# A change to a kernel

A Trainium2 kernel in Tile. Each change is traced through the code before it is run; then its result is given, and at the end why.

## The inputs

From the reference program:

~~~python
D_MODEL = 1024
BATCH = 1
SEQ = 128
DEPTH = 2
DEC_BATCH = 1
DEC_SEQ = 256
PAST_LEN = 128
GRID_W = 64
HEAD_DIM = 64
RWKV_HEADS = 4
NAT_HEADS = 4
HGRN_HEADS = 4
SWA_HEADS = 4
SWA_KV_HEADS = 2
RWKV_W = RWKV_HEADS * HEAD_DIM
NAT_W = NAT_HEADS * HEAD_DIM
HGRN_W = HGRN_HEADS * HEAD_DIM
SWA_W = SWA_HEADS * HEAD_DIM
SWA_KV_W = SWA_KV_HEADS * HEAD_DIM
D_MIX = RWKV_W + NAT_W + HGRN_W + SWA_W
RWKV_LORA_RANK = 64
RWKV_GATE_RANK = 128
RWKV_DECAY_SCALE = 0.6065306597126334
RWKV_LN_EPS = 64e-5
NAT_KH = 8
NAT_KW = 16
NAT_QCOLS = 16
NAT_KCOLS = 32
HGRN_CHUNK = 64
SWA_WINDOW = 128
SWA_BLOCK = 128
CTX_QBLOCK = 128
ROPE_BASE = 10000.0
FFN_HIDDEN = 4 * D_MODEL
NORM_EPS = 1e-6
MASK_VALUE = -1e30
N_MOD = 6
ATTN_SCALE = HEAD_DIM ** -0.5
D_IN = 3 * RWKV_W + RWKV_GATE_RANK + 4 * RWKV_LORA_RANK + 3 * NAT_W + 5 * HGRN_W + SWA_W + 2 * SWA_KV_W
kernel_name = 'hybrid_rwkv7_nat_hgrn2_swa_dit_step'
_first_inputs = setup_inputs
_narrow_inputs = setup_inputs
~~~

The reference program's inputs, by name, type and shape:

~~~text
x_prompt: float32 [1, 128, 1024]
x_sample: float32 [1, 256, 1024]
cache_nat_kv: float32 [1, 2, 2, 128, 4, 64]
cache_swa_kv: float32 [1, 2, 2, 128, 2, 64]
state_rwkv: float32 [1, 2, 2, 4, 64, 64]
state_hgrn: float32 [1, 2, 2, 4, 64, 64]
c: float32 [1, 1024]
c_ctx: float32 [1024]
norm_g: float32 [2, 4, 1024]
mod_w: float32 [2, 1024, 6144]
mod_b: float32 [2, 6144]
w_in: float32 [2, 1024, 3712]
w_out: float32 [2, 1024, 1024]
rw_mu_rkv: float32 [2, 2, 3, 256]
rw_mu_lora: float32 [2, 2, 2, 64]
rw_w0: float32 [2, 2, 256]
rw_w2: float32 [2, 2, 64, 256]
rw_a0: float32 [2, 2, 256]
rw_a2: float32 [2, 2, 64, 256]
rw_g2: float32 [2, 128, 256]
rw_kk: float32 [2, 256]
rw_ka: float32 [2, 256]
rw_rk: float32 [2, 4, 64]
rw_lnx_w: float32 [2, 256]
rw_lnx_b: float32 [2, 256]
nat_rpb: float32 [2, 4, 15, 31]
hg_lb_logits: float32 [2, 2, 256]
hg_norm: float32 [2, 256]
swa_sink: float32 [2, 4]
ffn_w1: float32 [2, 1024, 4096]
ffn_w2: float32 [2, 4096, 1024]
~~~

## The kernel

This version passes the check below. Parts that the changes do not touch are left out, as marked.

~~~python
from contextlib import ExitStack
import numpy as np
import concourse.bacc as bacc
import concourse.bass as bass
import concourse.tile as tile
from concourse import mybir
from concourse.bass_utils import run_bass_kernel_spmd
F32 = mybir.dt.float32
F32R = mybir.dt.float32r
U8 = mybir.dt.uint8
AF = mybir.ActivationFunctionType
ALU = mybir.AluOpType
AX = mybir.AxisListType
PSUM = bass.MemoryType.PSUM
DRAM = bass.MemoryType.DRAM
L = 2
D = 1024
T = 384
DECAY = 0.6065306597126334
NEG = -1e30
LEVELS = (64, 32, 16, 8, 4, 2, 1)
MASKS = (8, 4, 2, 1, 0)
P_MU, P_ML, P_W0, P_A0, P_KK, P_KA, P_RK, P_LW, P_LB, P_HN, P_HL, P_SK = (
    0, 12, 14, 18, 22, 24, 26, 28, 30, 32, 34, 42)
NP_ = 46
C_ID, C_BO, C_MK, C_ROT, C_COS, C_SIN, C_RS, C_HS, C_SG = (
    0, 128, 256, 384, 512, 768, 1024, 1408, 1792)
NC_ = 1793
def _constants():
# ... lines 30 to 52 left out
    c[:, C_HS:C_HS + T] = (n % 128 != 0)[None, :]
    win = np.zeros((128, 2, 384), np.float32)
    for qt in range(2):
        ok = np.abs(tok[None, :] - (i[:, None] + qt * 128)) <= 128
        win[:, qt, :256] = np.where(ok, 0.0, NEG)
    m = np.zeros((128, len(MASKS), 128), np.float32)
    m[:, -1] = np.eye(128)
    for j, h in enumerate(MASKS[:-1]):
        m[:, j] = (i[:, None] // (2 * h) == i[None, :] // (2 * h)) & (i[:, None] // h != i[None, :] // h)
    return c, m, win
def _heads(base, hs):
    return np.concatenate([np.arange(base + 64 * h, base + 64 * h + 64) for h in hs])
def _win_units():
    ar = np.arange
    units = [ar(n, n + 128) for n in range(0, 1920, 128)]
    units += [_heads(3200, (0, 2)), _heads(3200, (1, 3)), ar(3456, 3584), ar(3584, 3712), ar(1920, 2048), ar(2048, 2176)]
    units += [np.concatenate([_heads(2688, (h,)), _heads(2944, (h,))]) for h in range(4)]
    units += [ar(n, n + 128) for n in (2176, 2304, 2432, 2560)]
    return units
U_R, U_NQ, U_NV, U_SQ, U_SKV, U_HQ, U_F, U_HI, U_HG = 0, 9, 13, 15, 17, 19, 21, 25, 27
def _pack_win(w):
    out = np.empty((29, 128, 1024), np.float32)
    wk = w.reshape(8, 128, -1)
    for n, c in enumerate(_win_units()):
        out[n] = wk[:, :, c].transpose(1, 0, 2).reshape(128, 1024)
    return out
# ... lines 79 to 93 left out
def _pack_bias(rpb):
    out = np.zeros((128, 4, 2, 384), np.float32)
    q = np.arange(256)
    k = np.arange(256)
    dr = (k // 64)[None, :] - (q // 64)[:, None] + 7
    dc = np.clip((k % 64)[None, :] - (q % 64)[:, None], -15, 15) + 15
    ws = np.clip(q % 64 - 8, 0, 48)[:, None]
    ok = ((k % 64)[None, :] >= ws) & ((k % 64)[None, :] < ws + 16)
    for h in range(4):
        b = np.where(ok, rpb[h][dr, dc], np.float32(NEG))
        out[:, h, :, :256] = b.reshape(2, 128, 256).transpose(1, 0, 2)
    return out
def host_inputs(**inp):
    a = {k: np.asarray(v) for k, v in inp.items()}
    c, m, win = _constants()
    d = {
        "x": np.concatenate([a["x_prompt"][0], a["x_sample"][0]], 0),
        "cc": np.stack([a["c_ctx"].reshape(8, 128).T, a["c"][0].reshape(8, 128).T], 2).reshape(128, 16),
        "cst": c, "lvm": m.reshape(128, -1), "swm": win,
        "modw": a["mod_w"],
        "gmb": np.concatenate([a["norm_g"].reshape(L, 32, 128), a["mod_b"].reshape(L, 48, 128)], 1).transpose(2, 0, 1),
        "win": np.stack([_pack_win(a["w_in"][l]) for l in range(L)]),
        "wout": a["w_out"],
        "w1": a["ffn_w1"].reshape(L, 8, 128, 32, 128).transpose(0, 3, 2, 1, 4).reshape(L, 32, 128, 1024),
        "w2": a["ffn_w2"],
        "prm": np.stack([_pack_params(a, l) for l in range(L)]),
        "lora": np.concatenate([
            np.concatenate([a["rw_w2"], a["rw_a2"]], 2).transpose(0, 2, 1, 3).reshape(L, 128, 512),
# ... lines 122 to 126 left out
    }
    return {k: np.ascontiguousarray(v) for k, v in d.items()}
SHAPES = {
    "x": (T, D), "cc": (128, 16), "cst": (128, NC_), "lvm": (128, len(MASKS) * 128), "swm": (128, 2, 384),
    "modw": (L, D, 6 * D), "gmb": (128, L, 80),
    "win": (L, 29, 128, 1024), "wout": (L, D, D), "w1": (L, 32, 128, 1024), "w2": (L, 4 * D, D),
    "prm": (L, 128, NP_), "lora": (L, 128, 768), "nbias": (L, 128, 4, 2, 384),
    "cnat": (L, 2, 128, 256), "cswa": (L, 2, 128, 128),
    "srw": (L, 2, 4, 64, 64), "shg": (L, 2, 4, 64, 64),
}
OUTS = {
    "y": (T, D), "nat": (L, 2, 128, 256), "swa": (L, 2, 128, 128),
    "rwo": (L, 2, 4, 64, 64), "hgo": (L, 2, 4, 64, 64),
}
MIX = (5120, 12544, 15584)
P = {'wq': [8, 1, 4], 'hp': (0, 400), 'np': 3, 'we': 1, 'dp': [], 'ka': 0, 'kk': [], 'pw': '', 'lm': 'VVP', 'ld': 'VP', 'mf': 6.5, 'pq': [0], 'na': 2, 'nb': 2, 'pe': 'VAVA', 'xw': 4, 'fo': 28, 'wt': 4, 'xs': 2, 'mo': 60, 'mr': 7.5, 'rw': (1.4, 1.4), 'ao': (80, 100), 'ar': (1.7, 1.4), 'so': (120, 120), 'sr': (1.4, 1.7), 'ho': (0, 0), 'hr': (0.8, 0.9), 'hl': (4, 4), 'lv': (2.0, 2.0), 'ul': (1, 1), 'rw0': 1.4, 'ao0': 80, 'ar0': 1.7, 'so0': 100, 'sr0': 1.4, 'ho0': 0, 'hr0': 0.9, 'hl0': 6, 'lv0': 4.0, 'ul0': 2, 'rw1': 1.4, 'ao1': 100, 'ar1': 1.7, 'so1': 120, 'sr1': 1.7, 'ho1': 0, 'hr1': 0.9, 'hl1': 4, 'lv1': 2.0, 'ul1': 3}
def par(name, l):
    return P.get(f"{name}{l}", P[name][l])
class Nil:
    calls = 0
    part = 0
    def __getattr__(self, name):
        return self
    def __getitem__(self, i):
        return self
    def __call__(self, *a, **k):
        Nil.calls += 1
        return self
    def __enter__(self):
        return self
    def __exit__(self, *a):
        return False
class Arena:
    def __init__(self, tiles, widths, places=None):
        self.tiles, self.widths, self.places, self.items = tiles, widths, places, []
        self.cut = None
    def get(self, cols, top=False):
        cols = (cols + 31) // 32 * 32
        n = len(self.items)
        self.items.append([Nil.calls, None, cols, Nil.part, top])
        return Buf(self, n, *(self.places[n] if self.places else (0, 0)))
    def place(self):
        it = np.array([i[:4] for i in self.items])
        top = [i[4] for i in self.items]
        ends = np.cumsum(self.widths)
        starts = ends - self.widths
        life = it[:, 1] - it[:, 0]
        best, out = None, None
        for key in (-it[:, 2] * life, -it[:, 2], -life, it[:, 0], -it[:, 2] * np.sqrt(life)):
            for cap in (1000, 300, 100, 30, 0):
                cost, at = self.attempt(it, top, starts, ends, np.argsort(key, kind="stable"), cap)
                if at is not None and (best is None or cost < best):
                    best, out = cost, at
        if out is None:
            raise MemoryError(f"{sum(self.widths)} columns are too few")
        self.cost = best
        k = np.searchsorted(ends, out, side="right")
        return [(int(i), int(o - starts[i])) for i, o in zip(k, out)]
    def attempt(self, it, top, starts, ends, order, cap):
        at, done, cost = np.zeros(len(it), int), [], 0.0
        for n in order:
            a, b, c, part = it[n]
            d = np.array(done, int)
            lo, hi = at[d], at[d] + it[d, 2]
            far = np.maximum(it[d, 0] - b, a - it[d, 1])
            far = np.where((it[d, 3] != part) & (far > 0), far / P["xs"], far)
            cand = np.unique(np.concatenate([starts, ends - c, hi, lo - c]))
            k = np.minimum(np.searchsorted(ends, cand, side="right"), len(ends) - 1)
            if self.cut is not None and b > self.cut:
                cand, k = cand[k > 0], k[k > 0]
            cand = cand[(cand >= starts[k]) & (cand + c <= ends[k]) & (cand >= 0)]
            if not len(cand):
                return None, None
            if len(d):
                meet = (cand[:, None] < hi) & (cand[:, None] + c > lo)
                gap = np.where(meet, np.minimum(far, cap + 1), cap + 1).min(1)
            else:
# ... lines 204 to 207 left out
            at[n] = fit[-1] if top[n] else fit[0]
            done.append(n)
            if len(d):
                m = (at[n] < hi) & (at[n] + c > lo)
                cost += np.exp(-far[m] / 60.0).sum()
        return cost, at
class Buf:
    def __init__(self, arena, n, tile, lo):
        self.arena, self.n, self.tile, self.lo = arena, n, arena.tiles[tile], lo
    def free(self):
        self.arena.items[self.n][1] = Nil.calls
    def ap(self, *dims):
        n = int(np.prod(dims))
        t = self.tile[:, self.lo:self.lo + n]
        if len(dims) == 1:
            return t
        names = "abcde"[:len(dims)]
        kw = {n_: d for n_, d in zip(names[1:], dims[1:])}
        return t.rearrange(f"p ({' '.join(names)}) -> p {' '.join(names)}", **kw)
class Builder:
    def __init__(self, nc, tc, pools, io, dbg=None, places=None):
        self.places, self.arenas = places, []
        self.nc, self.tc, self.io, self.dbg = nc, tc, io, dbg
        self.pools = pools
        self.nunit = 0
        self.ready = []
        self.xs, self.xw, self.ntail = P['xw'], 4, 4
        self.wsets = {n: [(pools[n], n)] for n in ("ws", "wh", "wl")}
        self.turn = {n: 0 for n in self.wsets}
        self.low = (nc.vector, nc.vector, nc.gpsimd)
        self.phase, self.side = None, ExitStack()
    def pm(self):
        return self.pools["pm"].tile([128, 512], F32, name="pm", tag="pm")
    def pr(self):
        return self.pools["pr"].tile([128, 512], F32, name="pr", tag="pr")
    def pd(self):
        return self.pools["pd"].tile([128, 512], F32, name="pd", tag="pd")
    def pw(self, which):
        return self.pm() if self.win_left or str(which) not in P["pw"] else self.pd()
    def sums(self, kinds):
        self.kinds = kinds
        a = [self.bank(k) for k in kinds]
        return [a[0:2], a[2:4], a[4:6]]
    def bank(self, kind):
        return {"r": self.pr, "m": self.pm, "d": self.pd}[kind]()
    def tt(self, out, a, b, op=ALU.mult, eng=None):
        (eng or self.nc.vector).tensor_tensor(out, a, b, op=op)
    def stt(self, out, a, s, b, op0=ALU.mult, op1=ALU.mult):
        self.nc.vector.scalar_tensor_tensor(out, a, s, b, op0=op0, op1=op1)
    def ts(self, out, a, s1, s2=None, op0=ALU.mult, op1=ALU.bypass, eng=None):
        (eng or self.nc.vector).tensor_scalar(out, a, s1, s2, op0=op0, op1=op1)
    def act(self, out, a, fn, **kw):
        self.nc.scalar.activation(out, a, fn, **kw)
    def cp(self, out, a):
        self.nc.scalar.copy(out, a)
    def mm(self, out, l, r, start=True, stop=True):
        self.nc.tensor.matmul(out, l, r, start=start, stop=stop)
    def tr(self, out, a, k=128):
        self.nc.tensor.transpose(out, a, self.ident[:k, :k])
    def sigmoid_(self, e):
        self.act(e, e, AF.Ln, bias=1.0)
        self.act(e, e, AF.Exp, scale=-1.0)
    def split(self, h, l, x, l_eng=None):
        self.cp(h, x)
        self.tt(l, x, h.bitcast(F32), ALU.subtract, l_eng)
    def tap(self, name, ap, shape):
        if self.dbg is not None:
            d = self.nc.dram_tensor("dbg_" + name, shape, F32, kind="ExternalOutput").ap()
            self.nc.sync.dma_start(d, ap)
            self.dbg.append("dbg_" + name)
    def slot(self, name, dt):
        turns = self.wsets[name]
        pool, tag = turns[self.turn[name] % len(turns)]
        self.turn[name] += 1
        return pool.tile([128, 1024], dt, name=tag, tag=tag)
    def unit(self, src):
        if self.ready:
            return self.ready.pop(0)
        st = self.slot("ws", F32)
        self.nc.sync.dma_start(st, src)
        h, lo = self.slot("wh", F32R), self.slot("wl", F32R)
        self.nunit += 1
        self.split(h, lo, st, self.low[self.nunit % len(self.low)])
        return h, lo
    def prepare(self, srcs):
        assert not self.ready
        self.ready = [u for u in [self.unit(src) for src in srcs]]
    def close(self):
        if self.phase is not None:
            self.phase.close()
        self.phase = None
        self.static_slots()
    def static_slots(self):
        for n in self.wsets:
            self.wsets[n] = [(self.pools[n], n)]
    def pool(self, name, bufs, side="left"):
        return (self.phase if side == "left" else self.side).enter_context(
            self.tc.tile_pool(name=name, bufs=bufs, side=side, reuse_waits="tile"))
    def arena(self, tiles, widths):
        n = len(self.arenas)
        self.arenas.append(Arena(tiles, widths, self.places[n] if self.places else None))
        return self.arenas[-1]
    def open_mix(self):
        self.close()
        self.side.close()
        self.phase = ExitStack()
        tiles = [self.pool(f"m{i}", 1, "left" if i else "right").tile([128, w], F32, name=f"mix{i}") for i, w in enumerate(MIX)]
        self.mixing = self.arena(tiles, MIX)
        self.low = [{"V": self.nc.vector, "P": self.nc.gpsimd}[x] for x in P["lm"]]
        self.fl = lambda cols, hold=False: self.mixing.get(cols)
        self.rw = lambda cols, hold=False: self.mixing.get(cols, True)
    def open_x(self):
        if self.arenas:
            self.mixing.cut = Nil.calls
        self.side.close()
        a = self.pool("dx", 1, "right")
        self.x = [a.tile([128, D], F32, name=f"x{t}") for t in range(3)]
        self.gate = a.tile([128, 2, D], F32, name="gate")
    def open_dense(self):
        self.close()
        self.phase = ExitStack()
        self.low = [{"V": self.nc.vector, "P": self.nc.gpsimd}[x] for x in P["ld"]]
        n = MIX[1] - 4 * 4 * T
        a = self.pool("da", 1)
        self.fy = self.pool("db", 1)
        self.tmp = self.arena([a.tile([128, n], F32, name="tmp")], [n]).get
        p = self.pools
        for n, k, order in (("ws", self.xs, (0, 1)), ("wh", self.xw, (0, 1, 1)), ("wl", self.xw, (0, 1, 1))):
            q = self.pool("d" + n, k)
            self.wsets[n] = [((p[n], n), (q, "d" + n))[o] for o in order]
    def setup(self):
        nc, io, p = self.nc, self.io, self.pools
        nc.scalar.preload_act_table_set("natural_log_exp_and_others")
        c1 = p["c1"]
        cc = c1.tile([128, 8, 2], F32, name="cc")
        nc.sync.dma_start(cc, io["cc"].rearrange("p (k s) -> p k s", s=2))
        self.cst = cst = c1.tile([128, NC_], F32, name="cst")
        nc.scalar.dma_start(cst[:, 0:128], io["cst"][:, 0:128])
        self.ident = cst[:, C_ID:C_ID + 128]
        self.bo = cst[:, C_BO:C_BO + 128]
        self.eps = c1.tile([128, 3], F32, name="eps")
        nc.vector.memset(self.eps[:, 0:1], 1e-6)
        nc.vector.memset(self.eps[:, 1:2], 64e-5)
        st = c1.tile([128, 8, 32], F32, name="cstat")
        nc.gpsimd.memset(st, 0.0)
        e = c1.tile([128, 8, 2], F32, name="silu")
# ... lines 354 to 357 left out
        self.rows = [c1.tile([128, 512], F32, name=f"rows{i}") for i in range(2)]
        self.gmb = c1.tile([128, L, 80], F32, name="gmb")
# ... lines 360 to 362 left out
    def start(self):
        nc = self.nc
        self.load_x()
        acc = self.sums("rrrmmm")
        def out(q):
            for t in range(3):
                self.norm_out(t, q, acc[t][q], self.mods[0, 1], self.mods[0, 0], self.h)
        a = self.mod_sums(0, 1, 0)
        for t in range(3):
            self.norm_in(t, self.x[t], acc[t])
        b = self.mod_sums(0, 0, 0)
        self.mod_turn(0, 1, 0, a)
        a = self.mod_sums(0, 1, 1)
        self.mod_turn(0, 0, 0, b)
        self.low = [nc.vector]
        b = self.mod_sums(0, 0, 1)
        out(0)
        self.mod_turn(0, 1, 1, a)
        self.mod_turn(0, 0, 1, b)
        out(1)
        self.lvm = self.pools["c1"].tile([128, len(MASKS), 128], U8, name="lvm")
        b = self.tmp(len(MASKS) * 128)
        late = self.mods[0, 0][:, 0, 7:8]
        for dst, src in ((self.cst[:, 128:NC_], self.io["cst"][:, 128:NC_]), (b.ap(len(MASKS) * 128), self.io["lvm"])):
            nc.gpsimd.tensor_copy(dst[:, 0:1], late)
            nc.scalar.dma_start(dst, src)
        nc.gpsimd.tensor_copy(self.lvm, b.ap(len(MASKS), 128))
        b.free()
    def layer_params(self, l):
        nc, io, p = self.nc, self.io, self.pools
        self.prm = p["prm"].tile([128, NP_], F32, name="prm", tag="prm")
        nc.scalar.dma_start(self.prm, io["prm"][l])
        self.lora = p["prm"].tile([128, 768], F32, name="lora", tag="lora")
        nc.scalar.dma_start(self.lora, io["lora"][l])
        self.neg = p["prm"].tile([128, 32], F32, name="neg", tag="neg")
        self.ts(self.neg[:, 0:22], self.prm[:, P_MU:P_MU + 22], -1.0)
        self.ts(self.neg[:, 22:24], self.prm[:, P_KA:P_KA + 2], -1.0, 1.0, ALU.mult, ALU.add)
        return self.prm
    def mod_chunk(self, l, ch):
        for hf in range(2):
            yield from self.mod_half(l, ch, hf)
    def mod_half(self, l, ch, hf):
        ps = self.mod_sums(l, ch, hf)
        yield 1.9
        self.mod_turn(l, ch, hf, ps)
        yield 0.9
    def mod_sums(self, l, ch, hf):
        ps = self.pd()
        c0 = ch * 1024 + hf * 512
        for u in range(4):
            w = self.slot("ws", F32)
            self.nc.sync.dma_start(w, self.io["modw"][l, u * 256:u * 256 + 256, c0:c0 + 512].rearrange("(k p) n -> p k n", p=128))
            for k in range(2):
                n = u * 2 + k
                q = n % 4 * 32
                self.mm(ps[q:q + 32], self.cstat[:, n], w[:, k * 512:k * 512 + 512], n < 4, n >= 4)
        return ps
# ... lines 420 to 434 left out
    def mod_tile(self, l, ch):
        return self.pools["c1"].tile([128, 2, 8], F32, name=f"mod{l}{ch}")
    def mod_bias(self, l, ch):
        return self.gmb[:, l, 32 + ch * 8:40 + ch * 8].unsqueeze(1).broadcast_to([128, 2, 8])
    def mod_gain(self, l, ch, ks):
        if ch % 3:
            g = self.mods[l, ch][:, :, ks]
            gain = self.gmb[:, l, {1: 0, 2: 8, 4: 16, 5: 24}[ch]:][:, ks].unsqueeze(1).broadcast_to([128, 2, ks.stop - ks.start])
            if ch in (1, 4):
                self.stt(g, g, 1.0, gain, ALU.add, ALU.mult)
            else:
                self.tt(g, g, gain)
    def mod_done(self, l, ch):
        if ch in (2, 5):
            ps = self.pd()
            self.tr(ps[0:16, 0:128], self.mods[l, ch].rearrange("p s k -> p (s k)"))
            r = self.pools["mt"].tile([16, 128], F32, name="grow", tag="grow")
            self.cp(r, ps[0:16, 0:128])
            self.gates[l, ch] = self.pools["dram"].tile([16, 128], F32, name="gates", tag="gates")
            self.nc.gpsimd.dma_start(self.gates[l, ch], r)
    def spread_gate(self, l, ch):
        d = self.gates[l, ch].rearrange("(s k) n -> s (k n)", s=2)
        for st in range(2):
            self.nc.sync.dma_start(self.gate[:, st], d[st:st + 1].broadcast_to([128, 1024]))
    def rstd(self, out, ss, scale, eps):
        self.act(out, ss, AF.Ln, scale=scale, bias=self.eps[:, eps:eps + 1])
        self.act(out, out, AF.Exp, scale=-0.5)
    def prenorm(self, t, xt, G, M, h):
        ps = [self.bank(k) for k in self.kinds[2 * t:2 * t + 2]]
        self.norm_in(t, xt, ps)
        for q in range(2):
            self.norm_out(t, q, ps[q], G, M, h)
    def norm_in(self, t, xt, ps):
        nb, sb = self.tmp(1024), self.tmp(8)
        s, n = sb.ap(8), nb.ap(1024)
        self.act(n, xt, AF.Square, accum_out=s[:, 0:1])
        self.rstd(s[:, 1:2], s[:, 0:1], 1.0 / D, 0)
        self.ts(n[:, 0:512], xt[:, 0:512], s[:, 1:2])
        self.act(n[:, 512:1024], xt[:, 512:1024], AF.Identity, scale=s[:, 1:2])
        for k in range(8):
            self.tr(ps[k // 4][:, k % 4 * 128:k % 4 * 128 + 128], n[:, k * 128:k * 128 + 128])
        nb.free()
        sb.free()
    def norm_out(self, t, q, ps, G, M, h):
# ... lines 479 to 481 left out
        for j in range(4):
            k = q * 4 + j
            c = slice(j * 128, j * 128 + 128)
            if P["pe"][j] == "A":
                self.act(h32[:, j], ps[:, c], AF.Identity, scale=G[:, st, k:k + 1], bias=M[:, st, k:k + 1])
            else:
                self.ts(h32[:, j], ps[:, c], G[:, st, k:k + 1], M[:, st, k:k + 1], ALU.mult, ALU.add)
        sl = (slice(None), slice(q * 4, q * 4 + 4), slice(t * 128, t * 128 + 128))
        self.split(h[0][sl], h[1][sl], h32, self.nc.gpsimd if q in P["pq"] else None)
        hb.free()
    def postnorm(self, t, xt, acc, gate):
# ... lines 493 to 507 left out
    def h_pair(self):
        p = self.pools["h"]
        return (p.tile([128, 8, T], F32R, name="hh", tag="hh"), p.tile([128, 8, T], F32R, name="hl", tag="hl"))
    def fm(self, src, h):
        wh, wl = self.unit(src)
        ps = self.pd()
        o = ps[:, 0:T]
        for k in range(8):
            c = slice(k * 128, k * 128 + 128)
            self.mm(o, wh[:, c], h[0][:, k], k == 0, False)
            self.mm(o, wh[:, c], h[1][:, k], False, False)
            self.mm(o, wl[:, c], h[0][:, k], False, k == 7)
        return o
    def fm_first(self, srcs, h, halves=False):
        w = [self.unit(src) for src in srcs]
        ps = [self.pd(), self.pd()]
        order = ([(slice(0, T), range(4)), (slice(0, T), range(4, 8))] if halves else
                 [(slice(0, 256), range(8)), (slice(256, T), range(8))])
        for c, ks in order:
            for (wh, wl), o in zip(w, ps):
                for k in ks:
                    f = slice(k * 128, k * 128 + 128)
                    self.mm(o[:, c], wh[:, f], h[0][:, k, c], k == 0, False)
                    self.mm(o[:, c], wh[:, f], h[1][:, k, c], False, False)
                    self.mm(o[:, c], wl[:, f], h[0][:, k, c], False, k == 7)
        return [o[:, 0:T] for o in ps]
    def win(self, l, n, h):
        o = self.fm(self.io["win"][l, n], h)
        self.win_done()
        return o
    def tm(self, l, n, h, out):
        o = self.win(l, n, h)
        b = self.fl(T)
        f = b.ap(T)
        self.cp(f, o)
        ps = self.pm()[:, 0:T]
        for t in range(3):
            self.tr(ps[:, t * 128:t * 128 + 128], f[:, t * 128:t * 128 + 128])
        self.cp(out, ps.rearrange("q (t n) -> q t n", t=3))
        b.free()
    def rows_product(self, acc, yh, yl, w, first, last, tiles=(0, 1, 2)):
        wh, wl = w
        for t in tiles:
            tk = slice(t * 128, t * 128 + 128)
            for y, ws in ((yh, (wh, wl)), (yl, (wh,))):
                for wi in ws:
                    for hf in range(2):
                        self.mm(acc[t][hf], y[:, tk], wi[:, hf * 512:hf * 512 + 512],
                                first and y is yh and wi is wh, last and y is yl)
    def rwkv_in(self, l, h):
        self.raw = [self.rw(3 * T, True), self.rw(3 * T, True), self.rw(2 * T, True)]
        first = dict(zip((7, 8), self.fm_first([self.io["win"][l, U_R + n] for n in (7, 8)], h, l == 0)))
        for n in (7, 8, 0, 2, 4, 1, 3, 5):
            if n in first:
                o = first[n]
                self.win_done()
            else:
                o = self.win(l, U_R + n, h)
            dst = self.raw[n % 2].ap(3, T)[:, n // 2] if n < 6 else self.raw[2].ap(2, T)[:, n - 7]
            self.cp(dst, o)
            yield 3.9
        o = self.win(l, U_R + 6, h)
        self.gsb = self.rw(T, True)
        g = self.gsb.ap(T)
        self.act(g, o, AF.Exp, scale=-1.0)
        self.sigmoid_(g)
        yield 3.9
    def rwkv(self, l):
        nc, io, prm, neg = self.nc, self.io, self.prm, self.neg
        lora = self.lora
        wal = []
        for d in range(2):
            x = self.raw[2].ap(2, T)[:, d]
            db = self.rw(T + 1)
            dd = db.ap(T + 1)
            self.tt(dd[:, 1:T], x[:, 0:T - 1], x[:, 1:T], ALU.subtract)
            wb = self.rw(T, True)
            w = wb.ap(T)
            ml = P_ML + d
            if d == 0:
                self.ts(dd[:, 0:129:128], x[:, 0:129:128], -1.0)
                self.stt(w, dd[:, 0:T], prm[:, ml:ml + 1], x, ALU.mult, ALU.add)
            else:
                self.nc.vector.tensor_copy(dd[:, 128:385:256], x[:, 127:384:256])
                self.stt(w[:, ::-1], dd[:, 1:T + 1], neg[:, 12 + d:13 + d], x, ALU.mult, ALU.add)
            db.free()
            e = w[0:64]
            self.act(e, e, AF.Exp, scale=-2.0)
            self.sigmoid_(e)
            self.ts(e, e, 2.0, -1.0, ALU.mult, ALU.add)
            wal.append(wb)
            yield 1.5
        self.raw[2].free()
        pcb = self.rw(32, True)
        pc = pcb.ap(2, 4, 4)
        bonus, ops, self.steps = [], [[], []], {}
        for d in range(2):
            for p in range(2):
                if d == 0:
                    bonus.append(self.rw(T, True))
                ops[p].append(dict())
            yield from self.both(*(self.rwkv_unit(l, p, d, self.raw[p], wal[d], bonus[p], pc[:, p], ops[p][d])
                                   for p in range(2)), lag=par("ul", l))
            wal[d].free()
        Gb = self.rw(2 * 24 * 128, True)
        G = Gb.ap(2, 24, 128)
        for p in range(2):
            for d in range(2):
                yield from self.rwkv_products(G[:, :, (p * 2 + d) * 6:(p * 2 + d) * 6 + 6], ops[p][d])
        s0b = self.rw(512, True)
        s0 = s0b.ap(2, 256)[0:64]
        for d in range(2):
            nc.scalar.dma_start(s0[:, d].rearrange("v (h k) -> v h k", h=4), io["srw"][l, d].rearrange("h v k -> v h k"))
        yield from self.rwkv_inverse(G)
        ys = yield from self.both(*(self.rwkv_chain(l, p, G[:, :, p * 12:p * 12 + 12].rearrange("q e (d i) n -> q e d i n", d=2),
                                                    pc[:, p], *([o[n] for o in ops[p]] for n in ("RR", "SAV", "KT")), s0)
                                    for p in range(2)))
        for p in range(2):
            for o in ops[p]:
                for n in ("RR", "SAV", "KT"):
                    o[n].free()
        Gb.free()
        pcb.free()
        s0b.free()
        for p in range(2):
            yield from self.rwkv_post(p, ys[p], bonus[p])
        self.gsb.free()
    def rwkv_unit(self, l, p, d, xb, walb, bonus, pc, keep):
        nc, prm, neg = self.nc, self.prm, self.neg
        lora = self.lora
        u = d * 2 + p
# ... lines 639 to 642 left out
        c0 = d * 256 + p * 128
        zw = self.pr()[:, 0:T]
        self.mm(zw, lora[0:64, c0:c0 + 128], wal[0:64])
        za = self.pr()[:, 0:T]
        self.mm(za, lora[64:128, c0:c0 + 128], wal[64:128])
        self.act(sg, zw, AF.Exp, scale=-1.0, bias=neg[:, 14 + u:15 + u])
# ... lines 649 to 683 left out
        kk = kkb.ap(T)
# ... lines 685 to 709 left out
        KK = KKb.ap(3, 256)
# ... lines 711 to 740 left out
        ps = self.pr()
        for t in range(3):
            self.tr(ps[:, t * 128:t * 128 + 128], v[:, t * 128:t * 128 + 128])
        src = ps[:, 0:T].rearrange("q (t h n) -> q h t n", h=2, n=64)
# ... lines 745 to 760 left out
        for par in range(2):
# ... lines 762 to 770 left out
    def rwkv_inverse(self, G4):
        nc = self.nc
        dr = self.pools["dram"].tile([2, 2, 2, 24, 32, 32], F32, name="inv", tag="inv")
        q = 96
        for par in range(2):
            A = 64 - 64 * par
# ... lines 777 to 780 left out
        X = xb.ap(32, 32)[0:q]
# ... lines 782 to 794 left out
        for par in range(2):
            A = 64 - 64 * par
# ... lines 797 to 801 left out
        for g in range(2):
            gs = slice(g * 12, g * 12 + 12)
            ub = self.rw(2 * T)
            U, V = ub.ap(2, 12, 32)[:, 0], ub.ap(2, 12, 32)[:, 1]
            R = self.pr()[:, 0:T].rearrange("q (n k) -> q n k", k=32)
            for par in range(2):
                A = 64 - 64 * par
# ... lines 809 to 815 left out
            Z = self.pr()[:, 0:T].rearrange("q (n k) -> q n k", k=32)
            for par in range(2):
                A = 64 - 64 * par
# ... lines 819 to 826 left out
    def rwkv_chain(self, l, p, G, pc, RR, SAV, KT, s0):
        nc, io = self.nc, self.io
        stb = self.rw(512)
        S = stb.ap(4, 2, 64)
# ... lines 831 to 838 left out
        Y = yb.ap(2, T)
# ... lines 840 to 844 left out
        for i in range(4):
            par = i % 2
            A = 64 - 64 * par
# ... lines 848 to 931 left out
    def rwkv_post(self, p, yb, bonus):
        prm = self.prm
        Y = yb.ap(2, T)
        y = Y[:, 0]
        self.tt(y, y, Y[:, 1, ::-1], ALU.add)
        ps = self.pr()[:, 0:T]
# ... lines 938 to 941 left out
        ps = self.pr()[:, 0:T]
# ... lines 943 to 954 left out
        yield 4
    def y_block(self, n, src):
        if self.win_left:
            b = self.fl(T, True)
            self.cp(b.ap(T), src)
            self.kept.append((n, b))
        else:
            self.split(self.h[0][:, n], self.h[1][:, n], src)
    def win_done(self):
        self.win_left -= 1
        if not self.win_left:
            for n, b in self.kept:
                self.split(self.h[0][:, n], self.h[1][:, n], b.ap(T), self.nc.gpsimd)
                b.free()
            self.kept = []
    def softmax_pv(self, s, mx, n, q0):
        pass
    def nat_in(self, l, h):
        nc, io = self.nc, self.io
# ... lines 974 to 996 left out
        ps = self.pm()[:, 0:256]
# ... lines 998 to 1008 left out
        nc, io = self.nc, self.io
# ... lines 1010 to 1017 left out
        ps = self.pm()[:, 0:128]
# ... lines 1019 to 1031 left out
        ps = self.pm()[:, 0:128]
# ... lines 1033 to 1042 left out
    def rope(self, out, x):
        ps = self.pm()[:, 0:256]
        self.mm(ps, self.cst[:, C_ROT:C_ROT + 128], x)
        tb = self.fl(256)
        t = tb.ap(256)
        self.tt(t, ps, self.cst[:, C_SIN:C_SIN + 256])
        self.tt(out, x, self.cst[:, C_COS:C_COS + 256])
        self.tt(out, out, t, ALU.add)
        tb.free()
    def attention(self, l, which):
        nc, io, prm = self.nc, self.io, self.prm
# ... lines 1054 to 1130 left out
    def hgrn_lb(self, l):
        prm = self.prm
        t = self.pools["prm"].tile([128, 24], F32, name="lb", tag="lb")
        if l == 0:
# ... lines 1135 to 1143 left out
            sm = self.pools["c1"].tile([128, 2, 4], F32, name="lbsm")
# ... lines 1145 to 1155 left out
    def hgrn_in(self, l, h):
        nc, io = self.nc, self.io
        self.hq = [self.fl(2 * T, True) for _ in range(2)]
        self.hf = [self.fl(2 * T, True) for _ in range(2)]
        self.hv = self.fl(3 * 256, True)
        self.hg = [self.fl(T, True) for _ in range(2)]
        for p in range(2):
            o = self.win(l, U_HQ + p, h)
            tb = self.fl(T)
            t = tb.ap(T)
            self.act(t, o, AF.Exp, scale=-1.0)
            self.sigmoid_(t)
            q = self.hq[p].ap(2, T)
            for j in range(2):
                js = slice(j * 64, j * 64 + 64)
                for i in range(2):
                    self.tt(q[i * 64:i * 64 + 64, j], t[js], o[js])
            tb.free()
            yield 3.9
        for hd in range(4):
            o = self.win(l, U_F + hd, h)
            self.cp(self.hf[hd // 2].ap(2, T)[:, hd % 2], o)
            yield 3.9
        v = self.hv.ap(3, 256)
        for p in range(2):
            self.tm(l, U_HI + p, h, v[:, :, p * 128:p * 128 + 128])
            yield 4.2
        for p in range(2):
            o = self.win(l, U_HG + p, h)
            g = self.hg[p].ap(T)
            self.act(g, o, AF.Exp, scale=-1.0)
            self.sigmoid_(g)
            yield 3.9
    def hgrn(self, l):
        nc, io, prm = self.nc, self.io, self.prm
        self.hgrn_lb(l)
        s0b = self.fl(256, True)
        S0 = s0b.ap(4, 64)
        for d in range(2):
            nc.scalar.dma_start(S0[d * 64:d * 64 + 64], io["shg"][l, d].rearrange("h k v -> k h v"))
        V = self.hv.ap(3, 256)
        yield from self.both(*(self.hgrn_pair(l, p, V, S0) for p in range(2)), lag=par("hl", l))
        s0b.free()
        self.hv.free()
    def hgrn_pair(self, l, p, V, S0):
        nc, io, prm = self.nc, self.io, self.prm
# ... lines 1202 to 1215 left out
        mf, mb = slice(0, 64), slice(64, 128)
# ... lines 1217 to 1302 left out
        SC = scb.ap(2, 2, 64)
        fb = self.fl(128)
        fin = fb.ap(2, 64)
        for j in range(2):
            hd = 2 * p + j
            vs = slice(hd * 64, hd * 64 + 64)
            ps = self.pm()[:, 0:T]
            for c in range(3):
                self.tr(ps[:, c * 128:c * 128 + 128], eb.ap(2, 3, 128)[:, j, c])
            ktb = self.fl(T)
            self.cp(ktb.ap(T), ps)
            pu = self.pm()[:, 0:192].rearrange("q (c v) -> q c v", c=3)
            for c in range(3):
                self.mm(pu[:, c], ktb.ap(3, 128)[:, c], V[:, c, vs])
            self.cp(fin[:, j], pu[:, 0])
            nc.vector.tensor_copy(SC[mf, 0, j], S0[mf, hd])
            nc.vector.tensor_copy(SC[mb, 1, j], S0[mb, hd])
            self.stt(SC[mf, 1, j], S0[mf, hd], pend[mf, j * 3 + 1:j * 3 + 2], pu[mf, 1], ALU.mult, ALU.add)
            self.stt(SC[mb, 0, j], S0[mb, hd], pend[mb, j * 3 + 2:j * 3 + 3], pu[mb, 2], ALU.mult, ALU.add)
            ktb.free()
        for d in range(2):
            nc.scalar.dma_start(io["hgo"][l, d, 2 * p:2 * p + 2].rearrange("h k v -> k h v"), fin[d * 64:d * 64 + 64])
        fb.free()
        pe.free()
        eb.free()
        yield 3
        po = self.pm()[:, 0:T].rearrange("q (c j v) -> q c j v", c=3, j=2)
        for j in range(2):
            hd = 2 * p + j
            vs = slice(hd * 64, hd * 64 + 64)
            for c in range(3):
                cs = slice(c * 128, c * 128 + 128)
                self.mm(po[:, c, j], att[:, j, c], V[:, c, vs], True, c == 0)
                if c:
                    self.mm(po[:, c, j], qe[:, j, cs], SC[:, c - 1, j], False, True)
        ab.free()
        qeb.free()
# ... lines 1340 to 1345 left out
        z = zb.ap(T)
        po6 = po.rearrange("q c j v -> q (c j) v")
        for n in range(6):
            self.act(sq[:, n * 64:n * 64 + 64], po6[:, n], AF.Square, accum_out=ms[:, n:n + 1])
        self.rstd(ms, ms, 1.0 / 64, 0)
        self.tt(sb.ap(6, 64), po6, ms.unsqueeze(2).broadcast_to([128, 6, 64]))
        mb_.free()
        ps = self.pm()[:, 0:T]
        for t in range(3):
            self.tr(ps[:, t * 128:t * 128 + 128], sq[:, t * 128:t * 128 + 128])
        self.stt(z, ps, prm[:, P_HN + p:P_HN + p + 1], self.hg[p].ap(T))
        self.tap(f"yc{p}", z, (128, T))
        self.y_block(4 + p, z)
# ... lines 1359 to 1361 left out
        yield 4
    def merge(self, *gens, then=None):
        clock = [[g[0], i, g[2], g[1], g[3]] if isinstance(g, tuple) else [0.0, i, g, 1.0, 0] for i, g in enumerate(gens)]
        while clock or then:
            if then and not any(c[1] for c in clock):
                clock.append([now, len(gens), then, 1.0, 0])
                then = None
            clock.sort(key=lambda c: (c[0], c[1]))
            c = clock[0]
            now, Nil.part = c[0], c[1]
            try:
                if c[4]:
                    with self.tc.high_priority(offset=c[4]):
                        c[0] += self.step(c[2]) * c[3]
                else:
                    c[0] += self.step(c[2]) * c[3]
            except StopIteration:
                clock.remove(c)
    def step(self, gen):
        return next(gen)
    def both(self, a, b, lag=0):
        live, out, n = [a, b], {}, 0
        while live:
            for g in list(live):
                if g is b and a in live and n < lag:
                    continue
                try:
                    yield next(g)
                except StopIteration as e:
                    out[g] = e.value
                    live.remove(g)
            n += 1
        return out[a], out[b]
    def run(self, gen):
        self.merge(gen)
    def dense_end(self, units, nxt, save, ahead=()):
        w = [self.unit(src) for src, _ in units]
        if nxt is not None and not nxt[1]:
            self.static_slots()
        self.prepare(ahead)
        for t in range(3):
            for i, (src, y) in enumerate(units):
                self.rows_product(self.acc, *y, w[i], False, i == len(units) - 1, (t,))
            self.postnorm(t, self.x[t], self.acc[t], self.gate)
            if save is not None:
                (self.nc.sync if save is self.io["y"] else self.nc.scalar).dma_start(save[t * 128:t * 128 + 128], self.x[t])
            if nxt is not None:
                self.prenorm(t, self.x[t], self.mods[nxt[0], nxt[1] + 1], self.mods[nxt[0], nxt[1]], self.h)
            yield len(units) * 1.3
    def load_x(self):
        for t in range(3):
            self.nc.scalar.dma_start(self.x[t], self.home[t * 128:t * 128 + 128])
    def mix(self, l, extra=()):
        io, nc, h = self.io, self.nc, self.h
        self.open_mix()
        self.layer_params(l)
        self.win_left, self.kept = 29, []
        def attend(which):
            yield from (self.nat_in, self.swa_in)[which](l, h)
            yield from self.attention(l, which)
        def gated():
            yield from self.hgrn_in(l, h)
            yield from self.hgrn(l)
        self.run(self.rwkv_in(l, h))
        p = lambda n: par(n, l)
        self.merge((0, p("rw"), self.rwkv(l), p("hp")), (p("ao"), p("ar"), attend(0), 0), (p("so"), p("sr"), attend(1), 0), (p("ho"), p("hr"), gated(), 0), *extra, then=self.wout_early(l))
        self.open_dense()
    def wout_unit(self, l, n):
        return self.io["wout"][l, n * 128:n * 128 + 128], (self.h[0][:, n], self.h[1][:, n])
    def wout_early(self, l):
        assert not self.win_left and not self.kept
        self.open_x()
        self.load_x()
        self.spread_gate(l, 2)
        self.acc = self.sums("ddmmmr")
        for n in (2, 3, 6, 7, 4, 5):
            s, y = self.wout_unit(l, n)
            self.rows_product(self.acc, *y, self.unit(s), n == 2, False)
            yield 3.9 * P["we"]
    def wout(self, l):
        yield from self.dense_end([self.wout_unit(l, n) for n in (0, 1)], (l, 3), None, [self.io["w1"][l, n] for n in range(P["na"])])
    def ffn(self, l, layers):
        nc, io, h = self.nc, self.io, self.h
        fs = [self.fy.tile([128, 4, T], F32R, name=f"f{i}") for i in range(4)]
        self.acc = self.sums("rrrmmm")
        last = l == layers - 1
        tail = []
        for j in range(33):
            if j < 32:
                if j == 0:
                    first = self.fm_first([io["w1"][l, i] for i in range(2)], h)
                o = first[j] if j < 2 else self.fm(io["w1"][l, j], h)
                rb = self.tmp(T)
                r = rb.ap(T)
                self.act(r, o, AF.Relu)
                self.tt(r, r, r)
                fh, fl = (fs[j // 4 % 2 * 2 + i][:, j % 4] for i in range(2))
                self.split(fh, fl, r, nc.gpsimd if j % 2 else nc.vector)
                rb.free()
                yield 3.9
            if j:
                n = j - 1
                u = (io["w2"][l, n * 128:n * 128 + 128], [fs[n // 4 % 2 * 2 + i][:, n % 4] for i in range(2)])
                if n < 32 - self.ntail:
                    self.rows_product(self.acc, *u[1], self.unit(u[0]), n == 0, False)
                    yield 3.9
                else:
                    tail.append(u)
        self.spread_gate(l, 5)
        save = io["y"] if last else self.pools["dram"].tile([T, D], F32, name="xsave", tag="xsave")
        yield from self.dense_end(tail, None if last else (l + 1, 0), save, [] if last else [io["win"][l + 1, U_R + n] for n in (7, 8)[:P["nb"]]])
        self.home = save
    def build(self, layers=L):
        nc, io = self.nc, self.io
        self.open_x()
        self.open_dense()
        self.home = io["x"]
        self.setup()
        p = self.pools["h"]
        self.h = (p.tile([128, 8, T], F32R, name="hh"), p.tile([128, 8, T], F32R, name="hl"))
        def mod(l, chunks):
            for ch in chunks:
                yield from self.mod_chunk(l, ch)
        def later(chunks):
            for ch in chunks:
                yield from self.mod_chunk(*ch)
        self.start()
        for l in range(layers):
            self.mix(l, [(P["mo"], P["mr"], mod(l, (2, 4, 3)), 0)] if l == 0 else [])
            self.run(self.wout(l))
            chunks = [(l, 5)] if l == layers - 1 else [(l, 5)] + [(l + 1, n) for n in (1, 0, 2, 4, 3)]
            self.merge(self.ffn(l, layers), (P["fo"], P["mf"], later(chunks), 0))
        self.close()
        self.side.close()
def places(layers):
    nil = Nil()
    b = Builder(nil, nil, {n: nil for n in ("c1", "ws", "wh", "wl", "h", "prm", "mt", "pm", "pr", "pd", "dram")},
                {n: nil for n in (*SHAPES, *OUTS)})
    b.build(layers)
    return [a.place() for a in b.arenas]
def program(layers=L, dbg=None):
    nc = bacc.Bacc("TRN2", target_bir_lowering=False, num_devices=1)
    io = {}
    for n, s in SHAPES.items():
        io[n] = nc.dram_tensor(n, s, F32, kind="ExternalInput").ap()
    for n, s in OUTS.items():
        io[n] = nc.dram_tensor(n, s, F32, kind="ExternalOutput").ap()
    with tile.TileContext(nc, schedule_with_timeline_sim=True) as tc:
        with ExitStack() as es:
            pool = lambda n, b, **kw: es.enter_context(tc.tile_pool(name=n, bufs=b, **kw))
            pools = {
                "c1": pool("c1", 1), "ws": pool("ws", 3), "wh": pool("wh", 2), "wl": pool("wl", 2),
                "h": pool("h", 1), "prm": pool("prm", 1), "mt": pool("mt", 1),
                "pm": pool("pm", 6 - P["np"], space=PSUM), "pr": pool("pr", P["np"], space=PSUM), "pd": pool("pd", 2, space=PSUM),
                "dram": pool("dram", 2, space=DRAM),
            }
            Builder(nc, tc, pools, io, dbg, places(layers)).build(layers)
    return nc
def kernel(**inp):
    ins = host_inputs(**inp)
    nc = program()
    r = run_bass_kernel_spmd(nc, [ins], core_ids=[0])
    o = r.results[0]
    y = np.asarray(o["y"])
    return (y[None, 0:128], y[None, 128:384],
            np.asarray(o["nat"]).reshape(1, L, 2, 128, 4, 64), np.asarray(o["swa"]).reshape(1, L, 2, 128, 2, 64),
            np.asarray(o["rwo"])[None], np.asarray(o["hgo"])[None])
~~~

## The check

Each version is built for the chip and then run in the instruction-level simulator with its race detector on. The run must end, and the outputs must be finite and agree with the reference within bounds. A version can fail by a data race, a semaphore race, a deadlock, NaN or inf, wrong values, a read of memory that it has not written, or a refusal by the build. The simulator fills memory that was never written with NaN and refuses most reads of bytes that still belong to an earlier tile. Tile gives a tile its slot at its first write; tiles of one tag take their slots in the order in which the code first writes them, while other ready work may be reordered; a deadlock over slots is found when the kernel is built. The race detector takes semaphore waits and drains, with what follows from them, as order. Queue order serves between TensorE's matmuls and transposes, except in the row-tile case below; on another engine it does not order a compute instruction's write after an earlier compute instruction's read, whatever the distance. It also counts as data races, when nothing orders them, two engines on one PSUM bank and 32-partition quadrant, reads included; two matmuls from different row tiles of one tiling mode into one bank and quadrant; and two Pool instructions in which different Q7 cores both read or both write the same 16 partitions, the cores being counted from each operand's start partition. A wait on an engine's compute instruction covers its earlier compute instructions. Most reads of SBUF or PSUM bytes last written under another tensor's name are refused, padding included.

## Change 1, to the kernel above

~~~diff
--- before.py
+++ after.py
@@ -139,7 +139,7 @@
     "rwo": (L, 2, 4, 64, 64), "hgo": (L, 2, 4, 64, 64),
 }
 MIX = (5120, 12544, 15584)
-P = {'wq': [8, 1, 4], 'hp': (0, 400), 'np': 3, 'we': 1, 'dp': [], 'ka': 0, 'kk': [], 'pw': '', 'lm': 'VVP', 'ld': 'VP', 'mf': 6.5, 'pq': [0], 'na': 2, 'nb': 2, 'pe': 'VAVA', 'xw': 4, 'fo': 28, 'wt': 4, 'xs': 2, 'mo': 60, 'mr': 7.5, 'rw': (1.4, 1.4), 'ao': (80, 100), 'ar': (1.7, 1.4), 'so': (120, 120), 'sr': (1.4, 1.7), 'ho': (0, 0), 'hr': (0.8, 0.9), 'hl': (4, 4), 'lv': (2.0, 2.0), 'ul': (1, 1), 'rw0': 1.4, 'ao0': 80, 'ar0': 1.7, 'so0': 100, 'sr0': 1.4, 'ho0': 0, 'hr0': 0.9, 'hl0': 6, 'lv0': 4.0, 'ul0': 2, 'rw1': 1.4, 'ao1': 100, 'ar1': 1.7, 'so1': 120, 'sr1': 1.7, 'ho1': 0, 'hr1': 0.9, 'hl1': 4, 'lv1': 2.0, 'ul1': 3}
+P = {'wq': [8, 1, 4], 'hp': (0, 400), 'np': 3, 'we': 1, 'dp': [], 'ka': 0, 'kk': [], 'pw': '', 'lm': 'VVP', 'ld': 'VP', 'mf': 12, 'pq': [0], 'na': 2, 'nb': 2, 'pe': 'VAVA', 'xw': 4, 'fo': 28, 'wt': 4, 'xs': 2, 'mo': (60, 40), 'mr': (7.5, 7.5), 'ps': 6.4, 'po': 6, 'rw': (1.4, 1.4), 'ao': (80, 100), 'ar': (1.7, 1.4), 'so': (120, 120), 'sr': (1.4, 1.7), 'ho': (0, 0), 'hr': (0.8, 0.9), 'hl': (4, 4), 'lv': (2.0, 2.0), 'ul': (1, 1), 'rw0': 1.4, 'ao0': 80, 'ar0': 1.7, 'so0': 100, 'sr0': 1.4, 'ho0': 0, 'hr0': 0.9, 'hl0': 6, 'lv0': 4.0, 'ul0': 2, 'rw1': 1.4, 'ao1': 100, 'ar1': 1.7, 'so1': 120, 'sr1': 1.7, 'ho1': 0, 'hr1': 0.9, 'hl1': 4, 'lv1': 2.0, 'ul1': 3}
 def par(name, l):
     return P.get(f"{name}{l}", P[name][l])
 class Nil:
@@ -230,6 +230,7 @@
         self.nc, self.tc, self.io, self.dbg = nc, tc, io, dbg
         self.pools = pools
         self.nunit = 0
+        self.kept_w = {}
         self.ready = []
         self.xs, self.xw, self.ntail = P['xw'], 4, 4
         self.wsets = {n: [(pools[n], n)] for n in ("ws", "wh", "wl")}
@@ -283,12 +284,32 @@
     def unit(self, src):
         if self.ready:
             return self.ready.pop(0)
+        if isinstance(src, tuple):
+            h, lo = self.slot("wh", F32R), self.slot("wl", F32R)
+            self.nc.sync.dma_start(h, src[0])
+            self.nc.sync.dma_start(lo, src[1])
+            return h, lo
         st = self.slot("ws", F32)
         self.nc.sync.dma_start(st, src)
         h, lo = self.slot("wh", F32R), self.slot("wl", F32R)
         self.nunit += 1
         self.split(h, lo, st, self.low[self.nunit % len(self.low)])
         return h, lo
+    def presplit(self, l):
+        for name, n in [("win", U_R + 7), ("win", U_R + 8)] + [("win", n) for n in (0, 2, 4, 1, 3, 5, 6, *range(9, 29))] + [("wout", n) for n in (2, 3, 6, 7, 4, 5, 0, 1)]:
+            w = self.io[name][l, n] if name == "win" else self.io[name][l, n * 128:n * 128 + 128]
+            h, lo = self.unit(w)
+            out = []
+            for i, t in enumerate((h, lo)):
+                d = self.pools["spl"].tile([128, 1024], F32R, name=f"s{name}{n}{i}", tag=f"s{name}{n}{i}")
+                self.nc.sync.dma_start(d, t)
+                out.append(d)
+            self.kept_w[name, l, n] = tuple(out)
+            yield P["ps"]
+    def weight(self, name, l, n):
+        if (name, l, n) in self.kept_w:
+            return self.kept_w[name, l, n]
+        return self.io[name][l, n] if name in ("win", "w1") else self.io[name][l, n * 128:n * 128 + 128]
     def prepare(self, srcs):
         assert not self.ready
         self.ready = [u for u in [self.unit(src) for src in srcs]]
@@ -297,9 +318,11 @@
             self.phase.close()
         self.phase = None
         self.static_slots()
-    def static_slots(self):
+    def static_slots(self, spare=False):
         for n in self.wsets:
-            self.wsets[n] = [(self.pools[n], n)]
+            self.wsets[n] = [(self.pools[n], n)] * 2
+            if spare and n != "ws":
+                self.wsets[n].append((self.pools["ws"], "ws"))
     def pool(self, name, bufs, side="left"):
         return (self.phase if side == "left" else self.side).enter_context(
             self.tc.tile_pool(name=name, bufs=bufs, side=side, reuse_waits="tile"))
@@ -532,7 +555,7 @@
                     self.mm(o[:, c], wl[:, f], h[0][:, k, c], False, k == 7)
         return [o[:, 0:T] for o in ps]
     def win(self, l, n, h):
-        o = self.fm(self.io["win"][l, n], h)
+        o = self.fm(self.weight("win", l, n), h)
         self.win_done()
         return o
     def tm(self, l, n, h, out):
@@ -556,7 +579,7 @@
                                 first and y is yh and wi is wh, last and y is yl)
     def rwkv_in(self, l, h):
         self.raw = [self.rw(3 * T, True), self.rw(3 * T, True), self.rw(2 * T, True)]
-        first = dict(zip((7, 8), self.fm_first([self.io["win"][l, U_R + n] for n in (7, 8)], h, l == 0)))
+        first = dict(zip((7, 8), self.fm_first([self.weight("win", l, U_R + n) for n in (7, 8)], h, l == 0)))
         for n in (7, 8, 0, 2, 4, 1, 3, 5):
             if n in first:
                 o = first[n]
@@ -1397,7 +1420,7 @@
     def dense_end(self, units, nxt, save, ahead=()):
         w = [self.unit(src) for src, _ in units]
         if nxt is not None and not nxt[1]:
-            self.static_slots()
+            self.static_slots(True)
         self.prepare(ahead)
         for t in range(3):
             for i, (src, y) in enumerate(units):
@@ -1422,12 +1445,13 @@
         def gated():
             yield from self.hgrn_in(l, h)
             yield from self.hgrn(l)
+        self.static_slots(l > 0)
         self.run(self.rwkv_in(l, h))
         p = lambda n: par(n, l)
         self.merge((0, p("rw"), self.rwkv(l), p("hp")), (p("ao"), p("ar"), attend(0), 0), (p("so"), p("sr"), attend(1), 0), (p("ho"), p("hr"), gated(), 0), *extra, then=self.wout_early(l))
         self.open_dense()
     def wout_unit(self, l, n):
-        return self.io["wout"][l, n * 128:n * 128 + 128], (self.h[0][:, n], self.h[1][:, n])
+        return self.weight("wout", l, n), (self.h[0][:, n], self.h[1][:, n])
     def wout_early(self, l):
         assert not self.win_left and not self.kept
         self.open_x()
@@ -1469,7 +1493,7 @@
                     tail.append(u)
         self.spread_gate(l, 5)
         save = io["y"] if last else self.pools["dram"].tile([T, D], F32, name="xsave", tag="xsave")
-        yield from self.dense_end(tail, None if last else (l + 1, 0), save, [] if last else [io["win"][l + 1, U_R + n] for n in (7, 8)[:P["nb"]]])
+        yield from self.dense_end(tail, None if last else (l + 1, 0), save, [] if last else [self.weight("win", l + 1, U_R + n) for n in (7, 8)[:P["nb"]]])
         self.home = save
     def build(self, layers=L):
         nc, io = self.nc, self.io
@@ -1487,15 +1511,14 @@
                 yield from self.mod_chunk(*ch)
         self.start()
         for l in range(layers):
-            self.mix(l, [(P["mo"], P["mr"], mod(l, (2, 4, 3)), 0)] if l == 0 else [])
+            self.mix(l, [(par("mo", l), par("mr", l), mod(l, (2, 4, 3, 5)), 0)])
             self.run(self.wout(l))
-            chunks = [(l, 5)] if l == layers - 1 else [(l, 5)] + [(l + 1, n) for n in (1, 0, 2, 4, 3)]
-            self.merge(self.ffn(l, layers), (P["fo"], P["mf"], later(chunks), 0))
+            self.merge(self.ffn(l, layers), *([(P["fo"], P["mf"], later([(l + 1, n) for n in (1, 0)]), 0), (P["po"], 1.0, self.presplit(l + 1), 0)] if l < layers - 1 else []))
         self.close()
         self.side.close()
 def places(layers):
     nil = Nil()
-    b = Builder(nil, nil, {n: nil for n in ("c1", "ws", "wh", "wl", "h", "prm", "mt", "pm", "pr", "pd", "dram")},
+    b = Builder(nil, nil, {n: nil for n in ("c1", "ws", "wh", "wl", "h", "prm", "mt", "pm", "pr", "pd", "dram", "spl")},
                 {n: nil for n in (*SHAPES, *OUTS)})
     b.build(layers)
     return [a.place() for a in b.arenas]
@@ -1513,7 +1536,7 @@
                 "c1": pool("c1", 1), "ws": pool("ws", 3), "wh": pool("wh", 2), "wl": pool("wl", 2),
                 "h": pool("h", 1), "prm": pool("prm", 1), "mt": pool("mt", 1),
                 "pm": pool("pm", 6 - P["np"], space=PSUM), "pr": pool("pr", P["np"], space=PSUM), "pd": pool("pd", 2, space=PSUM),
-                "dram": pool("dram", 2, space=DRAM),
+                "dram": pool("dram", 2, space=DRAM), "spl": pool("spl", 1, space=DRAM),
             }
             Builder(nc, tc, pools, io, dbg, places(layers)).build(layers)
     return nc
~~~

### Trace

1. The hunks, in order.
- `P`: `mf` becomes 12, `mo` and `mr` become pairs, `ps` 6.4 and `po` 6 are new. These set emission order in `merge`.
- `kept_w`: a dictionary of DRAM tile pairs.
- `unit`: a tuple source takes a `wh` and a `wl` slot (F32R) and fills them by two `nc.sync` DMAs.
- `presplit`, `weight`: 37 units are split in SBUF and stored to pool `spl`, one tag per tile, [128, 1024] F32R.
- `static_slots(spare)`: the rotation has length 2, or 3 with tag `ws` (bufs 3) added for `wh` and `wl`.
- `win`, `rwkv_in`, `wout_unit`, the `ahead` list of `ffn`: sources come through `weight`.
- `dense_end`: `static_slots(True)` before `prepare(ahead)`.
- `mix`: `static_slots(l > 0)`.
- `build`: chunks (2, 4, 3, 5) run in every `mix`; `ffn(0)` is merged with chunks (1, 0) and `presplit(1)`.
- `places`, `program`: DRAM pool `spl`, bufs 1.

2. Are the new DMAs legal on SP? The store `dma_start(d, t)` has a float32r source and a float32r destination, and so do the loads `dma_start(h, src[0])` and `dma_start(lo, src[1])`. The Trainium skill, "DMA: Bandwidth & Descriptors", states that a float32r source is read as float32, so that a float32r destination always counts as a cast, and that a cast is possible only on SWDGE (GpSimd). It says this is enforced at build time. All four new DMA lines are issued from `self.nc.sync`, which is HWDGE. Every other printed DMA has an F32 destination: `st = self.slot("ws", F32)`, `prm`, `lora`, `xsave`, `gates`. The first offending line traced is the store in `presplit`: in the merge after `wout(0)` its clock starts at `po` = 6, so its first step stores `swin70`. This is a refusal at build, independent of schedule.

3. Emission order of `ffn(0)` against `presplit(1)`, had the DMAs been legal. `presplit` step k is emitted at clock 6 + 6.4k, k = 0..36; the last is at 236.4. `ffn` yields 3.9 for 32 `w1` steps and 28 `w2` steps (n < 32 − 4), 60 yields, so the step that enters `dense_end` runs at 234.0. Step 35 is at 230.0, before it. Step 36 (`wout` n = 1) is at 236.4, after it; that `dense_end` step yields 4 × 1.3 = 5.2 and moves `ffn` to 239.2.

4. Does `self.ready` reach the wrong consumer? At 234.0, `prepare(ahead)` fills `self.ready` with the pairs for `win` units 7 and 8 of layer 1 (`kept_w` holds them since clocks 6 and 12.4). At 236.4 `presplit` calls `self.unit(w)`, whose first lines are `if self.ready: return self.ready.pop(0)`. It receives `win` unit 7 and stores it as `kept_w["wout", 1, 1]`. Then `fm_first` in `rwkv_in(1)` pops unit 8 for `first[7]` and loads unit 8 again for `first[8]`. Both `raw[2]` halves come from unit 8, and `wout` rows 128:256 of layer 1 are replaced by `win` data. That gives wrong values, visible only in a run. At the start of the merge, `ready` holds two `w1` units from `wout(0)`; `ffn` at clock 0 pops both in `fm_first` before clock 6, so that end is sound.

5. Slots at `dense_end` of `ffn(0)`. The four tail units are taken under the dense rotation `(0, 1, 1)`: four consecutive turns give one or two tiles of tag `wh` (bufs 2) and the rest of `dwh` (bufs `xw` = 4). All four stay live until t = 2. After `static_slots(True)` two `ahead` units take turns from [`wh`, `wh`, `ws`]. At worst both fall on `wh` and wait for the tail tiles, whose readers are the `rows_product` matmuls. Those matmuls need nothing from the `ahead` loads, but the loads sit on the SP queue, and `spread_gate(l, 5)` on SP is emitted before them while `save` goes to `nc.scalar` for l = 0. The old code put both `ahead` units on `wh` as well, with a split behind them; the new rotation asks no more of that tag. No cycle shows in the printed lines.

6. Tag `ws` shared in `mix(1)`. Every third `wh` and `wl` slot now comes from `ws`; `turn["wh"]` and `turn["wl"]` advance together, so one unit takes two of the three `ws` slots. Both dtypes are 4 bytes, 4 KiB per partition, so the slot size stays. `mod_sums` of layer 1 also cycles four `ws` tiles per half, each read by its own two matmuls. `fm` emits all readers of a unit at once. The longest hold is an `ahead` unit, read in `fm_first` before the merge with `mod` begins. Each tile is written whole by a DMA before its first read, which closes the stale-name question.

7. PSUM pool `pd`, bufs 2. `mod_half` holds a `pd` tile across a yield of 1.9 × 7.5. In `mix`, `wout_early` takes `sums("ddmmmr")`, both `pd` slots, but `merge` starts it only when `not any(c[1] for c in clock)`, that is after `mod` has ended. In `ffn(0)` the hold lasts 1.9 × 12 = 22.8 while `fm` cycles the other slot; `mod_turn` is emitted later than several `fm` calls, each of which can reuse the slot the previous `fm` frees. `mod_turn` is partly left out, so its reads are not followed.

8. Moved modulation chunks. `mods[1, 1]` and `mods[1, 0]` are read by `prenorm` at 234.0. The chunks start at 28 and take 4 × 2.8 × 12 = 134.4, ending at 162.4, in time. Chunks (l, 2) and (l, 5) write tag `gates` (bufs 2) in `mix(l)`; `spread_gate(l, 2)` comes in `wout_early(l)` and `spread_gate(l, 5)` at the end of `ffn(l)`, both before `mix(l + 1)` writes the next two. Chunks 4 and 3 precede `wout(l)`. The call of `mod_done` lies in lines left out.

9. Coverage of `presplit`: 7, 8, 0, 2, 4, 1, 3, 5, 6 and 9..28 make 29 `win` units; the eight `wout` indices cover 0..7. Each `spl` tile has one writer, emitted before its load, and Tile tracks the DRAM tile. SBUF pools do not grow.

10. Weighing. Two faults were found. The float32r-destination DMAs on `nc.sync` (step 2) are met while the kernel is traced, on every schedule, before any simulation. The stolen `ready` entry (step 4) is also certain by the clock arithmetic but needs a run, and would give wrong values. The forecast is a refusal by the build at `self.nc.sync.dma_start(d, t)`; wrong values are the next likeliest result.

Verdict before the run: the build refuses it (chance of passing: 3 in 100).

### Result

The version was refused by the build.

~~~text
ValueError: only gpsimd can initiate dmas that cast (dtypes that differ, or float32r to float32r), but attempted to cast in_=AP(tensor=Tile(name='wh_3808', shape=VecI64([128, 1024]), dtype=dt.float32r, base_partition=0, manual_sbuf_range=None, manual_base_name=None, donated_from=None), offset=0, ap=[[1024, 128], [1, 1024]], const_val=None, runtime_checks=(), dep_tracking_offset=None) to out=AP(tensor=Tile(name='swin70_3812', shape=VecI64([128, 1024]), dtype=dt.float32r, base_partition=0, manual_sbuf_range=None, manual_base_name=None, donated_from=None), offset=0, ap=[[1024, 128], [1, 1024]], const_val=None, runtime_checks=(), dep_tracking_offset=None)
  line 1516, in build: self.merge(self.ffn(l, layers), *([(P["fo"], P["mf"], later([(l + 1, n) for n in (1, 0)]), 0), (P["po"], 1.0, self.presplit(l + 1), 0)] if l < layers - 1 else []))
  line 1400, in merge: c[0] += self.step(c[2]) * c[3]
  line 1404, in step: return next(gen)
  line 305, in presplit: self.nc.sync.dma_start(d, t)
~~~

## Trying a fix

Step 2 found this: the message's source `wh_3808` and destination `swin70_3812` are both float32r, and `self.nc.sync.dma_start(d, t)` issues that copy. The two loads in `unit` have the same slip, so all must move to `gpsimd`. Step 4's theft through `self.ready` must be closed too.

~~~diff
--- before.py
+++ after.py
@@ -287,6 +287,6 @@
         if isinstance(src, tuple):
             h, lo = self.slot("wh", F32R), self.slot("wl", F32R)
-            self.nc.sync.dma_start(h, src[0])
-            self.nc.sync.dma_start(lo, src[1])
+            self.nc.gpsimd.dma_start(h, src[0])
+            self.nc.gpsimd.dma_start(lo, src[1])
             return h, lo
         st = self.slot("ws", F32)
@@ -299,9 +299,11 @@
         for name, n in [("win", U_R + 7), ("win", U_R + 8)] + [("win", n) for n in (0, 2, 4, 1, 3, 5, 6, *range(9, 29))] + [("wout", n) for n in (2, 3, 6, 7, 4, 5, 0, 1)]:
             w = self.io[name][l, n] if name == "win" else self.io[name][l, n * 128:n * 128 + 128]
+            ready, self.ready = self.ready, []
             h, lo = self.unit(w)
+            self.ready = ready
             out = []
             for i, t in enumerate((h, lo)):
                 d = self.pools["spl"].tile([128, 1024], F32R, name=f"s{name}{n}{i}", tag=f"s{name}{n}{i}")
-                self.nc.sync.dma_start(d, t)
+                self.nc.gpsimd.dma_start(d, t)
                 out.append(d)
             self.kept_w[name, l, n] = tuple(out)
~~~

GpSimd may issue float32r copies, and the values are already rounded, so they should survive. With `ready` set aside, the last `presplit` step splits its own `wout` unit and units 7 and 8 reach `rwkv_in(1)`. After the two `ahead` units that step takes the third turn, at most three `ws` tiles, so the slots suffice. The risk is Pool-queue order against slot waits, or a fault in left-out lines. Passing is more likely than not. Chance of passing: 72 in 100.

The patched version passed the check.

The run confirms that GpSimd may issue these float32r copies and that the outputs stay within bounds; the patched version was not run on a chip. The patch cures the fault. It gives up SP for the stores and loads, which now share the Pool queue with splits. "so all must move to `gpsimd`" is too strong: by the rule, float32 views on both sides would be no cast either. No run tested the `ready` hunk alone.

## Why change 1 failed

The Trainium skill, "DMA: Bandwidth & Descriptors", reads a float32r source as float32, so a float32r destination always counts as a cast, and a cast needs GpSimd. Before the change, the printed SP and Activation DMAs wrote only `F32` tiles or DRAM tensors, and `split` made the float32r values on compute engines.

The second fault, which no run showed, has its own rule: while `self.ready` holds units for one consumer, no other generator may call `unit` unless it first sets `self.ready` aside, as the patch does.

On a chip. The build refuses this version, so no program exists and nothing reaches a chip.

The trace in hindsight. Step 2 decided it, down to the store met first. Step 2 miscounts in "All four new DMA lines": the change adds three, the two loads in `unit` and the store in `presplit`. The count in step 5 holds: four turns of `(0, 1, 1)` give one or two tiles of tag `wh`. The clocks 230.0, 234.0, 236.4, 239.2 and 162.4 recount correctly. Step 4 was not run; the patched version removes the theft by setting `ready` aside, and leaves the clocks as they were. Steps 7 and 8 rested on left-out lines (`mod_turn`, the call of `mod_done`); step 7 calls `mod_turn` partly left out, but none of its body is printed. The patched version passed, which settles the slot doubts of steps 5 to 7 for its own schedule.

To carry over. When a change adds a DMA on `nc.sync` or `nc.scalar`, check the dtypes of both sides: differing dtypes are a cast, a float32r destination counts as one even from a float32r source, and only GpSimd may issue a cast.
